# A change to a kernel

A Trainium2 kernel in Tile for eight cores. Each change is traced through the code before it is run; then its result is given, and at the end why.

## The inputs

From the reference program:

~~~python
D_MODEL = 1024
BATCH = 1
SEQ = 512
DEPTH = 2
CHUNK = 64
N_MIXERS = 2
N_LAYERS_A = (DEPTH + 1) // 2
N_LAYERS_B = DEPTH // 2
A_HEADS = 8
A_HEAD_DIM = 64
A_V_DIM = 2 * A_HEAD_DIM
Q_BLOCK = 128
T5_BUCKETS = 32
T5_MAX_DIST = 1024
B_HEADS = 16
B_HEAD_DIM = D_MODEL // B_HEADS
LEFT_CHUNKS = 8
BAND = (LEFT_CHUNKS + 1) * CHUNK
MAX_REL = 256
N_EXPERTS = 16
N_GROUPS = 4
E_PER_GROUP = N_EXPERTS // N_GROUPS
TOPK_GROUPS = 1
TOP_K = 2
D_FF_EXPERT = 512
NORM_EPS = 1e-6
NEG_INF = -1e30
kernel_name = "hybrid_diffattn_chunkattn_grouped_moe"
_drawn_inputs = setup_float32
def setup_float32(seed: int = 0) -> dict:
    key = jax.random.key(0)
    ks = jax.random.split(key, 24)
    D, F, E = D_MODEL, D_FF_EXPERT, N_EXPERTS
    nrm = lambda k, shape, s: jax.random.normal(k, shape, jnp.float32) * s
    gain = lambda k, shape: 1.0 + 0.02 * jax.random.normal(k, shape, jnp.float32)
    return {
        "x": nrm(ks[0], (BATCH, SEQ, D), 1.0),
        "c": nrm(ks[1], (BATCH, D), 1.0),
        "ada_w": nrm(ks[2], (DEPTH, D, 6 * D), 0.5 * D ** -0.5),
        "ada_b": nrm(ks[3], (DEPTH, 6 * D), 0.01),
        "norm_mix_g": gain(ks[4], (DEPTH, D)),
        "norm_ffn_g": gain(ks[5], (DEPTH, D)),
        "t5_bias": nrm(ks[6], (T5_BUCKETS, A_HEADS), 0.2),
        "a_w_qkv": nrm(ks[7], (N_LAYERS_A, D, 3 * D), D ** -0.5),
        "a_q_gain": gain(ks[8], (N_LAYERS_A, A_HEAD_DIM)),
        "a_k_gain": gain(ks[9], (N_LAYERS_A, A_HEAD_DIM)),
        "a_lambda": nrm(ks[10], (N_LAYERS_A, 4, A_HEAD_DIM), 0.1),
        "a_subln_g": gain(ks[11], (N_LAYERS_A, A_V_DIM)),
        "a_w_o": nrm(ks[12], (N_LAYERS_A, D, D), D ** -0.5),
        "b_w_qkv": nrm(ks[13], (N_LAYERS_B, D, 3 * D), D ** -0.5),
        "b_q_gain": gain(ks[14], (N_LAYERS_B, B_HEAD_DIM)),
        "b_k_gain": gain(ks[15], (N_LAYERS_B, B_HEAD_DIM)),
        "b_rel_bias": nrm(ks[16], (N_LAYERS_B, B_HEADS, 2 * MAX_REL + 1), 0.2),
        "b_w_o": nrm(ks[17], (N_LAYERS_B, D, D), D ** -0.5),
        "router_w": nrm(ks[18], (D, E), D ** -0.5),
        "router_bias": nrm(ks[19], (E,), 0.01),
        "moe_w_gate": nrm(ks[20], (DEPTH, E, D, F), D ** -0.5),
        "moe_w_up": nrm(ks[21], (DEPTH, E, D, F), D ** -0.5),
        "moe_w_down": nrm(ks[22], (DEPTH, E, F, D), F ** -0.5),
    }
def setup_float32(seed=0):
    import zlib
    import numpy as np
    out = dict(_drawn_inputs(seed))
    spreads = {}
    factors = {'norm_mix_g': 4.612,
     'a_q_gain': 7.605,
     'a_k_gain': 5.93,
     'a_subln_g': 3.519,
     'b_q_gain': 8.0,
     'b_k_gain': 8.0,
     'b_rel_bias': 4.97}
    for name, (base, spread) in spreads.items():
        noise = np.random.default_rng([zlib.crc32(name.encode()), seed]).standard_normal(out[name].shape)
        drawn = base * np.exp(spread * noise) if base else spread * noise
        out[name] = __import__('jax').numpy.asarray(drawn.astype(out[name].dtype))
    for name, factor in factors.items():
        out[name] = (out[name] * factor).astype(out[name].dtype)
    return out
def setup_inputs():
    return {k: jnp.asarray(v).astype(jnp.bfloat16) for k, v in setup_float32(0).items()}
~~~

## The kernel

This version passes the check below. Parts that the changes do not touch are left out, as marked.

~~~python
import math
import numpy as np
import ml_dtypes
import concourse.bass as bass
from concourse import mybir
ACT = mybir.ActivationFunctionType
ALU = mybir.AluOpType
AX = mybir.AxisListType
BF = mybir.dt.bfloat16
FH = mybir.dt.float16
FR = mybir.dt.float32r
F32 = mybir.dt.float32
G = [list(range(8))]
EPS = 1e-6
NEG = -1e30
ALLAX = ("core_a", "core_b", "hbm")
def input_shard_spec():
    return {
        "t5_bias": (None, ALLAX),
        "b_rel_bias": (None, ALLAX, None),
        "a_w_o": (None, None, "hbm"),
        "b_w_o": (None, None, "hbm"),
        "moe_w_gate": (None, ALLAX, None, None),
        "moe_w_up": (None, ALLAX, None, None),
        "moe_w_down": (None, ALLAX, None, None),
    }
def _bucket(rel):
    ret = 16 if rel > 0 else 0
    n = abs(rel)
    if n < 8:
        return ret + n
    large = 8 + int(np.float32(math.log(n / 8.0)) / np.float32(math.log(128.0)) * 8)
    return ret + min(large, 15)
def kernel(tc, ins, outs):
    nc = tc.nc
    out = outs[0]
    ins = {k: v[tuple(slice(None) for _ in v.shape)] for k, v in ins.items()}
    V, S, PE, GP, SP = nc.vector, nc.scalar, nc.tensor, nc.gpsimd, nc.sync
# ... lines 39 to 41 left out
    iota = np.tile(np.arange(1, 129, dtype=np.float32)[None], (128, 1))
# ... lines 43 to 61 left out
    r8_d = nc.inline_tensor(r8, name="rows8")
    pid = SP.partition_id()
    vecA_d = nc.dram_tensor("vecA_d", (1, 640), BF)
    vecB_d = nc.dram_tensor("vecB_d", (2, 640), BF)
    import contextlib
    with contextlib.ExitStack() as st:
        wp = st.enter_context(tc.tile_pool(name="weights", bufs=1))
        cp = st.enter_context(tc.tile_pool(name="consts", bufs=1))
        act = st.enter_context(tc.tile_pool(name="acts", bufs=1))
        work = st.enter_context(tc.tile_pool(name="work", bufs=2))
        small = st.enter_context(tc.tile_pool(name="small", bufs=4))
        ps = st.enter_context(tc.tile_pool(name="ps", bufs=1, space=bass.MemoryType.PSUM))
        def P1(name="one", dt=F32):
            return ps.tile([128, 512] if dt == F32 else [128, 1024], dt, tag="one", bufs=8, name=name)
        PEO = lambda: tc.manual_schedule(engines={mybir.EngineType.PE})
        def after(*instrs):
            es = contextlib.ExitStack()
            for x_ in instrs:
                es.enter_context(tc.issue_after(x_.ins))
            return es
        epst = cp.tile([128, 1], F32, name="epst")
        V.memset(epst[:], EPS)
# ... lines 84 to 86 left out
        cT = cp.tile([128, 8], BF, name="cT")
        SP.dma_start(out=cT[:], in_=ins["c"][0, :].rearrange("(p t) -> p t", t=8))
        adasrc = [ins["ada_w"][L].rearrange("(p t) n -> p t n", t=8) for L in range(2)]
        adaA = wp.tile([128, 8, 256], BF, tag="ada0", name="adaA")
        for m in range(2):
            SP.dma_start(out=adaA[:, :, m * 128:(m + 1) * 128], in_=adasrc[0][:, :, bass.ds(pid * 128 + m * 1024, 128)])
        def XH(shape, dt, name):
            return act.tile(shape, dt, tag="xh", bufs=4, name=name)
        xall0 = [XH([128, 2, 1024], BF, f"xall0_{i}") for i in range(2)]
        xsrc = ins["x"][0].rearrange("(b p) d -> p b d", p=128)
        wqkv = [wp.tile([128, 8, 384], BF, name=f"wqkv{L}") for L in range(2)]
        big = []
        hold = []
        def bdma(o, i):
            ins_ = SP.dma_start(out=o, in_=i)
            if len(big) >= 3:
                tc.add_manual_dep(ins_.ins, big[-3], mybir.DependencyInfo(mybir.DependencyClass.Sync, mybir.DependencyReason.DATA),
                                  reason="throttle")
            if hold:
                tc.add_manual_dep(ins_.ins, hold[0], mybir.DependencyInfo(mybir.DependencyClass.Sync, mybir.DependencyReason.DATA),
                                  reason="hold")
            big.append(ins_.ins.name)
            return ins_
        def load_qkv(L, f, ss_=(0, 1, 2)):
            src = ins[["a_w_qkv", "b_w_qkv"][L]][0].rearrange("(t p) n -> p t n", p=128)
            for s in ss_:
                f(wqkv[L][:, :, s * 128:(s + 1) * 128], src[:, :, bass.ds(pid * 128 + s * 1024, 128)])
        for i in range(2):
            SP.dma_start(out=xall0[i][:], in_=xsrc[:, 2 * i:2 * i + 2, :])
        load_qkv(0, lambda o, i: SP.dma_start(out=o, in_=i), (0, 1))
        vecs = cp.tile([44, 128], BF, name="vecs")
        vecg = cp.tile([5, 128], BF, name="vecg")
        S.dma_start(out=vecs[32:34, :], in_=ins["ada_b"][0, :].rearrange("(m q) -> m q", q=1024)[0:2, bass.ds(apid * 128, 128)])
        S.dma_start(out=vecs[0:16, :], in_=ins["norm_mix_g"].rearrange("l (t q) -> (l t) q", q=128))
        S.dma_start(out=vecs[16:32, :], in_=ins["norm_ffn_g"].rearrange("l (t q) -> (l t) q", q=128))
        S.dma_start(out=vecs[34:38, :], in_=ins["ada_b"][0, bass.ds(apid * 512 + 2048, 512)].rearrange("(j q) -> j q", q=128))
        S.dma_start(out=vecs[38:44, :], in_=ins["ada_b"][1, bass.ds(apid * 768, 768)].rearrange("(j q) -> j q", q=128))
        cbf = cp.tile([128, 7, 128], FH, name="cbft")
        GP.dma_start(out=cbf[:].rearrange("p a b -> p (a b)"), in_=cbf_d[:, :])
        ident, J, tri_t, blko, ones, ones128, iota_t = [cbf[:, i, :] for i in range(7)]
        identb = cp.tile([128, 128], BF, name="identb")
        V.tensor_copy(identb[:], ident)
        vdum = cp.tile([128, 1], FH, name="vdum")
        V.tensor_copy(vdum[:], iota_t[:, bass.ds(vpid, 1)])
        for i, nme in enumerate(["a_q_gain", "a_k_gain", "b_q_gain", "b_k_gain"]):
            GP.dma_start(out=vecg[i:i + 1, :].rearrange("a (r q) -> a r q", r=2),
                         in_=ins[nme][:, :].unsqueeze(1).to_broadcast([1, 2, 64]))
        GP.dma_start(out=vecg[4:5, :], in_=ins["a_subln_g"][:, :])
        t5 = cp.tile([32, 1], BF, name="t5")
        GP.dma_start(out=t5[:], in_=ins["t5_bias"][:, :])
        t5oh = cp.tile([32, 640], BF, name="t5oh_t")
        GP.dma_start(out=t5oh[:], in_=oh_d[:, :])
        vB = cp.tile([2, 640], BF, name="vB")
        GP.dma_start(out=vB[:, 255:640], in_=ins["b_rel_bias"][0, :, 0:385])
        r8t = cp.tile([8, 641], F32, name="r8t")
        GP.dma_start(out=r8t[:], in_=r8_d[:, :])
        ctab = cp.tile([128, 34], F32, name="ctab")
        lamt = cp.tile([128, 256], BF, name="lamt")
        rwb = cp.tile([128, 8, 16], BF, name="rwb")
        rbb = cp.tile([128, 16], BF, name="rbb")
        xres = act.tile([128, 512], BF, name="xres")
        def loads_small():
            SP.dma_start(out=ctab[:], in_=tab_d[bass.ds(pid, 1), :].to_broadcast([128, 34]))
            SP.dma_start(out=lamt[:], in_=ins["a_lambda"].rearrange("a l d -> a (l d)").to_broadcast([128, 256]))
            SP.dma_start(out=rwb[:], in_=ins["router_w"].rearrange("(t p) e -> p t e", p=128))
            SP.dma_start(out=rbb[:], in_=ins["router_bias"].unsqueeze(0).to_broadcast([128, 16]))
            SP.dma_start(out=xres[:], in_=ins["x"][0][bass.ds((pid // 2) * 128, 128), bass.ds((pid % 2) * 512, 512)])
        wo = [wp.tile([128, 8, 512], BF, name=f"wo{L}") for L in range(2)]
        def load_wo(L):
            src = ins[["a_w_o", "b_w_o"][L]][0].rearrange("(t p) n -> p t n", p=128)
            for h in range(2):
                bdma(wo[L][:, 4 * h:4 * h + 4, :], src[:, 4 * h:4 * h + 4, :])
        wg, wu, wd = [[], []], [[], []], [[], []]
        def load_moe(L):
            for e in range(2):
                wg[L].append(wp.tile([128, 8, 512], BF, tag=f"wg{e}", name=f"wg{L}{e}"))
                wu[L].append(wp.tile([128, 8, 512], BF, tag=(f"ada{e}" if L else f"wu0{e}"), name=f"wu{L}{e}"))
                wd[L].append(wp.tile([128, 4, 1024], BF, tag=f"wd{e}", name=f"wd{L}{e}"))
# ... lines 165 to 173 left out
        def loads_rest():
            adaB = wp.tile([128, 8, 512], BF, tag="ada1", name="adaB")
            for h in range(2):
                bdma(adaB[:, 4 * h:4 * h + 4, :], adasrc[0][:, 4 * h:4 * h + 4, bass.ds(pid * 512 + 2048, 512)])
            load_wo(0)
            load_moe(0)
            ada1 = wp.tile([128, 8, 768], BF, tag="ada0", name="ada1")
            for h in range(4):
                bdma(ada1[:, 2 * h:2 * h + 2, :], adasrc[1][:, 2 * h:2 * h + 2, bass.ds(pid * 768, 768)])
            load_qkv(1, bdma)
            load_wo(1)
            return adaB, ada1
        AGP = dict(repeat="R p f -> S p R f")
        A2P = dict(rearrange="R p S f -> S p R f")
        class coll:
            def __init__(self, *outs_):
                self.outs = outs_
            def __enter__(self):
                self.cm = tc.collective(replica_groups=G, shared_outs=[o for o in self.outs], sems=len(self.outs))
                self.cc = self.cm.__enter__()
                self.inc = {}
                return self
            def send(self, k, i, kw):
                self.inc[k] = self.cc.remote_dma_broadcast_einops(self.outs[k], i, remote_sem=self.cc.sems[k], **kw)
            def get(self, k):
                self.cc.wait_inc(self.cc.sems[k], self.inc[k], acquire=[self.outs[k]])
            def __exit__(self, *a):
                return self.cm.__exit__(*a)
        def AG(o, i, kw=AGP):
            with coll(o) as c_:
                c_.send(0, i, kw)
                c_.get(0)
        def A2A(o, i):
            AG(o, i, A2P)
        c32 = cp.tile([128, 8], F32, name="c32")
        V.tensor_copy(c32[:], cT[:])
        th = cp.tile([128, 8], F32, name="cth")
        S.activation(th[:], c32[:], ACT.Exp, scale=-1.0)
        silu = cp.tile([128, 8, 2], BF, name="siluc")
# ... lines 213 to 217 left out
        identf = cp.tile([128, 128], F32, name="identf")
        V.tensor_copy(identf[:], ident)
        vt = cp.tile([128, 44], F32, name="vtf")
        vg = cp.tile([128, 5], F32, name="vgf")
        def vec_T(dst, src, n):
            vp_ = P1("vt", BF)
            PE.transpose(vp_[:, 0:n], src[:], identb[0:n, 0:n])
            V.tensor_copy(dst[:], vp_[:, 0:n])
        def last(eng):
            return next(type("I", (), {"ins": i_}) for i_ in reversed(nc.cur_bb.bb.instructions) if i_.engine == eng.engine)
        def ada_mm(w, n, brow, name, pre=None):
            mp = P1("modps")
            for j in range(n):
                for t in range(8):
                    PE.matmul(mp[:, 2 * j:2 * j + 2], lhsT=w[:, t, j * 128:(j + 1) * 128], rhs=silu[:, t, :],
                              start=(t == 0), stop=(t == 7))
            if pre:
                pre(last(PE))
            mm = cp.tile([128, n], F32, name=name)
            V.tensor_reduce(mm[:], mp[:, 0:2 * n].rearrange("p (j s) -> p j s", s=2), AX.X, ALU.add)
            V.tensor_tensor(mm[:], mm[:], vt[:, brow:brow + n], ALU.add)
            ma = cp.tile([128, 8, n], F32, name=name + "all")
            AG(ma[:], mm[:])
            return ma
        def sync_dep(a, b):
            tc.add_manual_dep(a.ins, b.ins.name, mybir.DependencyInfo(mybir.DependencyClass.Sync, mybir.DependencyReason.DATA),
                              reason="order")
        def warm(n, pin=None, rhs=None, lhsT=None):
            wt = P1("warm")
            for k in range(n):
                mm = PE.matmul(wt[:], lhsT=identb[:] if lhsT is None else lhsT, rhs=wo[0][:, 0, :] if rhs is None else rhs,
                               start=True, stop=True)
                if k == 0 and pin is not None:
                    sync_dep(mm, pin)
        class M:
            pass
        MD = [M(), M()]
        def mods_mix(L, sh, sc):
            o = MD[L]
            o.sh1 = sh
            o.A1 = cp.tile([128, 8], F32, name=f"A1_{L}")
            V.scalar_tensor_tensor(o.A1[:], sc, 1.0, vt[:, 8 * L:8 * L + 8], ALU.add, ALU.mult)
        def mods_ffn(L, g1, sh2, sc2, g2):
            o = MD[L]
            o.sh2 = sh2
            o.A2 = cp.tile([128, 8], F32, name=f"A2_{L}")
            V.scalar_tensor_tensor(o.A2[:], sc2, 1.0, vt[:, 16 + 8 * L:24 + 8 * L], ALU.add, ALU.mult)
            def sel(src, name):
                r = cp.tile([128, 4], F32, name=name)
                V.tensor_scalar(r[:], src[:, 0:4], s0, None, ALU.mult)
                V.scalar_tensor_tensor(r[:], src[:, 4:8], s1, r[:], ALU.mult, ALU.add)
                return r
            rows = []
            for nm, src in (("g1", g1), ("g2", g2)):
                gs = sel(src, f"{nm}s{L}")
                dg = work.tile([128, 4, 128], FH, tag="b512", bufs=6, name="gdiag")
# ... lines 274 to 277 left out
                row = cp.tile([128, 512], F32, tag=f"{nm}row", name=f"{nm}row{L}")
# ... lines 279 to 282 left out
            Arw = cp.tile([128, 4, 16], F32, name=f"Arw{L}")
            V.tensor_tensor(Arw[:], rwsel[:], A2s[:].unsqueeze(2).to_broadcast([128, 4, 16]), ALU.mult)
            o.Ahl = cp.tile([128, 4, 2, 16], FH, name=f"Ahl{L}")
            V.tensor_copy(o.Ahl[:, :, 0, :], Arw[:])
            V.tensor_tensor(o.Ahl[:, :, 1, :], Arw[:], o.Ahl[:, :, 0, :], ALU.subtract)
            shl = cp.tile([128, 2, 8], FH, name=f"shl{L}")
# ... lines 289 to 295 left out
            o.off = cp.tile([128, 16], F32, name=f"off{L}")
            V.tensor_copy(o.off[:], op[:, 0:16])
        def pow_(o, i):
            S.activation(o, i, ACT.Ln, bias=epst[:])
            S.activation(o, o, ACT.Exp, scale=-0.5)
        blkr = cp.tile([128, 128], FR, name="blkr")
        V.tensor_copy(blkr[:], blko)
        ones128r = cp.tile([128, 128], FR, name="ones128r")
        V.tensor_copy(ones128r[:], ones128)
        def prep_tiles(L):
            o = MD[L]
            o.whi = act.tile([128, 8, 384], FH, tag="whi", name="whi")
            o.qsh = act.tile([8, 256], FR, tag="qsh", name="qsh")
            o.vsh = act.tile([128, 128], F32, tag="vsh", name="vsh")
        def prep_w(L):
            o, w = MD[L], wqkv[L]
            o.wlo = act.tile([128, 8, 256], FH, tag="xg", name="wlo") if L == 0 else None
            for t in range(8):
                if t % 2:
                    S.activation(o.whi[:, t, 0:256], w[:, t, 0:256], ACT.Copy, scale=o.A1[:, t:t + 1])
                else:
                    V.tensor_scalar(o.whi[:, t, 0:256], w[:, t, 0:256], o.A1[:, t:t + 1], None, ALU.mult)
            for t in range(8):
                if L and t % 2:
                    V.tensor_scalar(o.whi[:, t, 256:384], w[:, t, 256:384], o.A1[:, t:t + 1], None, ALU.mult)
                else:
                    S.activation(o.whi[:, t, 256:384], w[:, t, 256:384], ACT.Copy, scale=o.A1[:, t:t + 1])
            if L == 0:
                for t in range(8):
                    V.scalar_tensor_tensor(o.wlo[:, t, :], w[:, t, 0:256], o.A1[:, t:t + 1], o.whi[:, t, 0:256],
                                           ALU.mult, ALU.subtract)
        def prep_sh(L):
            o, w = MD[L], wqkv[L]
            shb = small.tile([128, 8], FH, tag="shbq", name="shbq")
            V.tensor_copy(shb[:], o.sh1)
            sp = P1("shps")
            for t in range(8):
                PE.matmul(sp[:, 0:384], lhsT=shb[:, t:t + 1].to_broadcast([128, 128]), rhs=w[:, t, :], start=(t == 0), stop=(t == 7))
            V.tensor_scalar(o.qsh[:], sp[0:8, 0:256], r8t[:, 640:641], None, ALU.mult)
            V.tensor_copy(o.vsh[:], sp[:, 256:384])
        def stats(ms):
            lnv = small.tile([128, 4], F32, tag="lnv", name="lnv")
            S.activation(lnv[:], ms, ACT.Ln, bias=epst[:])
            se = small.tile([128, 2, 4], F32, tag="se", name="se")
            S.activation(se[:, 0, :], lnv[:], ACT.Exp, scale=0.5)
            V.tensor_scalar(se[:, 1, :], ms, EPS, EPS, ALU.add, ALU.mult)
            rstd = small.tile([128, 4], F32, tag="rstdc", name="rstdc")
            S.activation(rstd[:], lnv[:], ACT.Exp, scale=-0.5)
            rp = P1("rowps")
            PE.matmul(rp[0:8, 0:128], lhsT=se[:].rearrange("p k b -> p (k b)"), rhs=identf[:], start=True, stop=True)
            rows = act.tile([8, 4, 128], FR, tag="rows", name="rows")
            V.tensor_tensor(rows[:], rp[0:8, 0:128].unsqueeze(1).to_broadcast([8, 4, 128]),
                            r8t[:, 0:512].rearrange("p (b f) -> p b f", b=4), ALU.mult)
            return rstd, rows[:].rearrange("p b f -> p (b f)")
        def qkv(L, xT, torder, ms, side=None, st_after=()):
            o = MD[L]
            qps = [P1("qps"), P1("kps")]
            vpb = [P1("vps0"), P1("vps1")]
            v = act.tile([128, 4, 128], FH, tag="v", name="v")
            nrm = []
            for g in range(2):
# ... lines 357 to 362 left out
                if g == 0:
                    with after(*st_after):
                        rstd, rows = stats(ms)
            if L == 0:
                prep_sh(0)
            def vproj(b):
                vp = vpb[b // 2][:, (b % 2) * 128:(b % 2) * 128 + 128]
                for t in torder:
                    PE.matmul(vp, lhsT=xT(t, b), rhs=o.whi[:, t, 256:384], start=(t == torder[0]), stop=(t == torder[-1]))
            def fin(s):
                if L == 0:
                    for t in torder:
                        PE.matmul(qps[s][:], lhsT=o.wlo[:, t, s * 128:(s + 1) * 128], rhs=xT(t), start=False, stop=False)
                PE.matmul(qps[s][:], lhsT=o.qsh[:, s * 128:(s + 1) * 128], rhs=rows, start=False, stop=True)
                sq = work.tile([128, 512], FR, tag="f512", bufs=4, name="sq")
                S.activation(sq[:], qps[s][:], ACT.Square)
                return sq
            def norm(s, sq):
                sp = P1("ssps")
                PE.matmul(sp[:], lhsT=blkr[:], rhs=sq[:], start=True, stop=False)
                PE.matmul(sp[:], lhsT=ones8r[:], rhs=rows, start=False, stop=True)
                rs = work.tile([128, 512], F32, tag="f512", bufs=4, name="rs")
                S.activation(rs[:], sp[:], ACT.Ln)
                S.activation(rs[:], rs[:], ACT.Exp, scale=-0.5)
                qn = act.tile([128, 512], F32 if L == 0 else FH, tag=f"qn{s}", name=f"qn{s}")
                V.scalar_tensor_tensor(qn[:], qps[s][:], (qg[L][:], kg[L])[s], rs[:], ALU.mult, ALU.mult)
                nrm.append(qn)
# ... lines 390 to 404 left out
        def attention(L, qn, kn, v):
            o2 = act.tile([128, 4, 2, 128], FH, tag="o2", name="o2")
            op = P1("oTps")
            ST = {}
            def score(i):
                K = (i + 1) * 128
                nmax = small.tile([128, 2], F32, tag="nmax", name="nmax")
                p = work.tile([128, 2, 512], FH, tag="p", bufs=3, name="p")
                sums = small.tile([128, 2], F32, tag="sums", name="sums")
                dg = work.tile([128, 2, 128], FH, tag="pdiag", bufs=4, name="pdiag")
                r = small.tile([128, 2], F32, tag="rr", name="rr")
# ... lines 416 to 429 left out
            NM = 1 if L == 0 else 2
            def A(i):
                K = (i + 1) * 128
                p, dg = ST[i]
                aTs = []
                for n in range(NM):
# ... lines 436 to 440 left out
                    aT = work.tile([128, 512], FH, tag="b512", bufs=6, name="aT")
# ... lines 442 to 447 left out
            def B(i):
# ... lines 449 to 457 left out
                if L == 0:
                    sq = work.tile([128, 128], FR, tag="sqi", bufs=2, name="sqi")
# ... lines 460 to 464 left out
            def C(i):
                if L:
                    return
                oi = op[:, i * 128:(i + 1) * 128]
                sp = P1("ssps")
                PE.matmul(sp[:, 0:128], lhsT=ones128r[:], rhs=ST[i][:], start=True, stop=True)
                rs = work.tile([128, 128], F32, tag="rsi", bufs=2, name="rsi")
                pow_(rs[:], sp[:, 0:128])
                V.scalar_tensor_tensor(o2[:, i, 0, :], oi, sub[:], rs[:], ALU.mult, ALU.mult)
                V.tensor_copy(o2[:, i, 1, :], o2[:, i, 0, :])
# ... lines 475 to 500 left out
            oall = act.tile([128, 8, 128], FH, tag="oall", name="oall")
            A2A(oall[:], o2[:].rearrange("p b h f -> p (b h) f"))
            return oall
        def proj(L, oall, xr):
            o = MD[L]
            x2 = act.tile([128, 512], F32, tag="x2f", name="x2f")
            x2b = act.tile([128, 2, 256], FH, tag="x2b", name="x2b")
            pk = small.tile([128, 17], F32, tag="pk", name="pk")
            hls = []
            yp2 = [P1(f"yps{c}") for c in range(2)]
            for c in range(2):
                for h in range(8):
                    PE.matmul(yp2[c][:, 0:256], lhsT=oall[:, h, :], rhs=wo[L][:, h, c * 256:c * 256 + 256], start=(h == 0), stop=(h == 7))
            for c in range(2):
                cs = slice(c * 256, c * 256 + 256)
                yp = yp2[c]
                tmp = work.tile([128, 256], F32, tag="f512", bufs=4, name="xtmp")
                V.tensor_tensor(tmp[:], yp[:, 0:256], o.g1row[:, cs], ALU.mult)
                V.tensor_tensor(x2[:, cs], tmp[:], xr[:, cs], ALU.add)
                tp = P1("x2tps")
                for j in range(2):
                    PE.transpose(tp[:, j * 128:(j + 1) * 128], x2[:, c * 256 + j * 128:c * 256 + (j + 1) * 128], identf[:])
                hl = work.tile([128, 2, 2, 128], FH, tag="b512", bufs=6, name="x2hl")
                S.copy(hl[:, 0, :, :].rearrange("p a b -> p (a b)"), tp[:, 0:256])
                V.tensor_tensor(hl[:, 1, :, :].rearrange("p a b -> p (a b)"), tp[:, 0:256],
                                hl[:, 0, :, :].rearrange("p a b -> p (a b)"), ALU.subtract)
                hls.append(hl)
                S.copy(x2b[:, c, :], x2[:, cs])
            jnk = work.tile([128, 512], BF, tag="b512", bufs=6, name="jnk")
            S.activation(jnk[:], x2[:], ACT.Square, scale=1 / 32.0, accum_out=pk[:, 16:17])
            lp_ = P1("lgps")
            for c in range(2):
                for j in range(2):
                    J_ = 2 * c + j
                    PE.matmul(lp_[:, 0:32], lhsT=hls[c][:, 0, j, :], rhs=o.Ahl[:, J_, :, :].rearrange("p a b -> p (a b)"),
                              start=(J_ == 0), stop=False, skip_group_check=True)
                    PE.matmul(lp_[:, 0:16], lhsT=hls[c][:, 1, j, :], rhs=o.Ahl[:, J_, 0, :],
                              start=False, stop=(J_ == 3), skip_group_check=True)
            V.tensor_reduce(pk[:, 0:16], lp_[:, 0:32].rearrange("p (s e) -> p e s", s=2), AX.X, ALU.add)
            warm(8)
            pka = small.tile([128, 8, 17], F32, tag="pka", bufs=1, name="pka")
            x2all = [XH([128, 8, 256], FH, f"x2all{c}") for c in range(2)]
            with coll(pka[:], x2all[0][:], x2all[1][:]) as c_:
                c_.send(0, pk[:], AGP)
                c_.send(1, x2b[:, 0, :], AGP)
                c_.send(2, x2b[:, 1, :], AGP)
                for k in range(3):
                    c_.get(k)
            return x2, x2all, pka
        def route(L, pka):
            o = MD[L]
            def T(shape, name, dt=F32):
                return small.tile(shape, dt, tag=name, bufs=1, name=name)
            pv = pka[:].rearrange("p (b h) c -> p b h c", h=2)
            lg = T([128, 4, 17], "lg")
            warm(5, V.tensor_tensor(lg[:], pv[:, :, 0, :], pv[:, :, 1, :], ALU.add))
            rstd = T([128, 4], "rstd")
            pow_(rstd[:], lg[:, :, 16])
            z = T([128, 4, 16], "z")
            V.tensor_tensor(z[:], lg[:, :, 0:16], rstd[:].unsqueeze(2).to_broadcast([128, 4, 16]), ALU.mult)
            V.scalar_tensor_tensor(z[:], z[:], -80.0, o.off[:].unsqueeze(1).to_broadcast([128, 4, 16]), ALU.max, ALU.add)
            S.activation(z[:], z[:], ACT.Exp, scale=-1.0)
# ... lines 563 to 565 left out
            nrstd = T([128, 4], "nrstd")
            V.tensor_scalar(nrstd[:], rstd[:], -1.0, None, ALU.mult)
            sel = T([128, 4, 16], "sel")
            V.tensor_tensor(sel[:], sco[:], rb[:].unsqueeze(1).to_broadcast([128, 4, 16]), ALU.add)
# ... lines 570 to 602 left out
            V.reciprocal(den[:], den[:])
            gsel = T([128, 4, 2], "gsel")
            V.tensor_tensor(gsel[:], wv[:, :, bass.ds(vpid * 2, 2)], den[:].unsqueeze(2).to_broadcast([128, 4, 2]), ALU.mult)
            pp = P1("posps")
            ppv = pp[:, 0:8].rearrange("p (b e) -> p b e", e=2)
            for b in range(4):
                for b2 in range(b + 1):
                    PE.matmul(ppv[:, b, :], lhsT=(tri_t if b2 == b else ones), rhs=mk[:, b2, :], start=(b2 == 0), stop=(b2 == b))
            for b in range(4):
                PE.matmul(pp[:, 8:10], lhsT=ones, rhs=mk[:, b, :], start=(b == 0), stop=(b == 3))
            warm(4)
            posm = T([128, 4, 2], "posm")
            V.tensor_tensor(posm[:], ppv, mk[:], ALU.mult)
            o.cnt = T([128, 1], "cnt", mybir.dt.int32)
            V.tensor_reduce(o.cnt[:], pp[:, 8:10], AX.X, ALU.max)
            return (rstd, nrstd), gsel, posm
        TORD = (0, 1, 4, 5, 2, 3, 6, 7)
        def moe(L, x2all, rstd, gsel, posm):
            o = MD[L]
            rstd, nrstd = rstd
            def onehot(P, posm):
                for b in range(4):
                    for e in range(2):
                        if b * 2 + e >= 6:
                            ta = work.tile([128, 128], FH, tag="rsi", bufs=2, name="ohabs")
                            S.activation(ta[:], iota_t, ACT.Abs, scale=-1.0, bias=posm[:, b, e:e + 1])
                            S.activation(P[:, b, e, :], ta[:], ACT.Relu, scale=nrstd[:, b:b + 1], bias=rstd[:, b:b + 1])
                        else:
                            V.tensor_scalar(P[:, b, e, :], iota_t, posm[:, b, e:e + 1], rstd[:, b:b + 1], ALU.is_equal, ALU.mult)
            def slots(P, posm, eng, scr=None):
                Pg = act.tile([128, 4, 2, 128], FH, tag="E", name="Pg")[:] if scr is None else scr[1]
                Gm = act.tile([128, 2, 4, 128], FH, tag="Gm", name="Gm")[:] if scr is None else scr[2]
                xg = act.tile([128, 8, 256], FH, tag="xg", name="xg")
                for n, t in enumerate(TORD):
                    if n % 2 == 0:
                        gp = P1("gps")
                    src = gp[:, (n % 2) * 256:(n % 2) * 256 + 256]
                    c = (t % 4) // 2
                    for b in range(4):
                        PE.matmul(src, lhsT=x2all[c][:, 2 * b + t // 4, (t % 2) * 128:(t % 2) * 128 + 128],
                                  rhs=P[:, b, :, :].rearrange("p e s -> p (e s)"), start=(b == 0), stop=(b == 3))
                    if n % 2 == 1:
                        V.tensor_scalar(xg[:, t, :], src, o.A2[:, t:t + 1], o.sh2[:, t:t + 1], ALU.mult, ALU.add)
                    else:
                        S.activation(xg[:, t, :], src, ACT.Identity, bias=o.sh2[:, t:t + 1], scale=o.A2[:, t:t + 1])
                for b in range(4):
                    for e in range(2):
                        eng.tensor_scalar(Pg[:, b, e, :], iota_t, posm[:, b, e:e + 1], gsel[:, b, e:e + 1], ALU.is_equal, ALU.mult)
                o.xg_done = last(V)
                def ffmm(w, e):
                    fp = P1("ffn")
                    for f in range(4):
                        for t in TORD:
                            PE.matmul(fp[:, f * 128:(f + 1) * 128], lhsT=w[e][:, t, f * 128:(f + 1) * 128],
                                      rhs=xg[:, t, e * 128:(e + 1) * 128], start=(t == 0), stop=(t == 7))
                    return fp
                sg = []
                for e in range(2):
                    gp = ffmm(wg[L], e)
                    th_ = work.tile([128, 512], F32, tag="f512", bufs=4, name="thh")
# ... lines 663 to 667 left out
                    sg.append(th_)
                with after(last(PE)):
                    gtp = P1("gtps", FH)
                    for e in range(2):
                        for b in range(4):
                            PE.transpose(gtp[:, (e * 4 + b) * 128:(e * 4 + b + 1) * 128], Pg[:, b, e, :], ident)
                V.tensor_copy(Gm.rearrange("p e b s -> p (e b s)"), gtp[:])
                hes = []
                for e in range(2):
                    up = ffmm(wu[L], e)
                    he = work.tile([128, 4, 128], FH, tag="b512", bufs=6, name="he")
# ... lines 679 to 681 left out
                for e in range(2):
                    he = hes[e]
                    y = work.tile([128, 2, 512], FH, tag="p", bufs=3, name="y")
                    for h in range(2):
# ... lines 686 to 689 left out
                        if h:
                            S.copy(y[:, 1, :], yp[:])
                        else:
                            V.tensor_copy(y[:, 0, :], yp[:])
                    ys.append(y)
                for c in range(2):
                    for b in range(4):
                        sp_ = P1("scat")
                        for h in range(2):
                            for e in range(2):
                                PE.matmul(sp_[:, h * 256:(h + 1) * 256], lhsT=Gm[:, e, b, :], rhs=ys[e][:, h, c * 256:(c + 1) * 256],
                                          start=(e == 0), stop=(e == 1))
                        o_ = part[c][:, 2 * b:2 * b + 2, :].rearrange("p h f -> p (h f)")
                        if scr is not None:
                            V.tensor_tensor(o_, sp_[:], o_, ALU.add)
                        elif b % 2:
                            S.copy(o_, sp_[:])
                        else:
                            V.tensor_copy(o_, sp_[:])
                o.scat_done = last(PE)
            P0 = act.tile([128, 4, 2, 128], FH, tag="P", name="P")
            onehot(P0, posm)
            nmax = nc.values_load(o.cnt[0:1, 0:1], min_val=0, max_val=512,
                                  skip_runtime_bounds_check_because="a count of at most 512 tokens")
            part = [act.tile([128, 8, 256], FH, tag=f"part{c}", name=f"part{c}") for c in range(2)]
            if L == 0:
                mods_mix(1, mC[:, 0:8], mC[:, 8:16])
                prep_tiles(1)
            with tc.If(nmax > 128, preferred_fallthrough_block=False) as cmp:
                slots(P0, posm, GP)
                s1_, s2_ = XH([128, 2, 1024], FH, "ovP"), XH([128, 1024], FH, "ovG")
                P, Pg = [s1_[:, u, :].rearrange("p (b e s) -> p b e s", b=4, e=2) for u in range(2)]
                Gm = s2_[:].rearrange("p (e b s) -> p e b s", b=4, e=2)
                pk_ = small.tile([128, 4, 2], F32, tag="posk", bufs=1, name="posk")
                V.tensor_copy(pk_[:], posm[:])
                with tc.For_i(1, (nmax + 127) // 128, 1):
                    V.tensor_scalar(pk_[:], pk_[:], -128.0, None, ALU.add)
                    onehot(P, pk_)
                    slots(P, pk_, V, (P, Pg, Gm))
                if L == 0:
                    prep_w(1)
                    prep_sh(1)
            with cmp.Else():
                slots(P0, posm, GP)
                if L == 0:
                    with after(o.xg_done):
                        prep_w(1)
                    with after(o.scat_done):
                        prep_sh(1)
            return part
        def reduce_mm(rec):
            zps = []
            for c in range(2):
                zp = P1("zps")
                for r in range(8):
                    PE.matmul(zp[:, 0:256], lhsT=ident, rhs=rec[c][:, r, :], start=(r == 0), stop=(r == 7))
                zps.append(zp)
            return zps
        def reduce_c(L, zp, c):
            o = MD[L]
            tmp = work.tile([128, 256], F32, tag="f512", bufs=4, name="xtmp")
            V.tensor_tensor(tmp[:], zp[:, 0:256], o.g2row[:, c * 256:(c + 1) * 256], ALU.mult)
            return tmp
        def startup(mmA):
            vec_T(vt, vecs, 44)
# ... lines 755 to 757 left out
        vA = cp.tile([1, 640], BF, name="vA")
# ... lines 759 to 761 left out
        V.tensor_copy(vB[:, 0:255], vB[:, 255:256].to_broadcast([2, 255]))
        xT0 = [XH([128, 4, 512], BF, f"xT0_{i}") for i in range(2)]
        for t2 in range(4):
            tp = P1("xtps", BF)
            for b in range(4):
                for k in range(2):
                    t = 2 * t2 + k
                    PE.transpose(tp[:, k * 512 + b * 128:k * 512 + (b + 1) * 128],
                                 xall0[b // 2][:, b % 2, t * 128:(t + 1) * 128], identb[:])
            if t2 == 0:
                d_ = []
                load_qkv(0, lambda o, i: d_.append(SP.dma_start(out=o, in_=i)), (2,))
                sync_dep(d_[0], last(PE))
                with after(d_[0]):
                    loads_small()
            dst = xT0[t2 // 2][:, 2 * (t2 % 2):2 * (t2 % 2) + 2, :].rearrange("p a f -> p (a f)")
            if t2 % 2:
                S.copy(dst, tp[:])
            else:
                V.tensor_copy(dst, tp[:])
        def xTa(t, b=None):
            v_ = xT0[t // 4]
            return v_[:, t % 4, :] if b is None else v_[:, t % 4, b * 128:(b + 1) * 128]
        warm(3, rhs=xT0[0][:, 2, :])
        prep_tiles(0)
        prep_w(0)
        whi_done = last(V)
        xt_done = last(S)
        SP.dma_start(out=vecA_d[:, :], in_=vA[:])
        SP.dma_start(out=vecB_d[:, :], in_=vB[:])
        def toep(name, d, row):
            b = cp.tile([128, 512], BF, name=name)
            base = d[row:row + 1, 0:640]
            SP.dma_start(out=b[:], in_=bass.AP(base.tensor, base.offset, [[1, 128], [1, 512]]))
            GP.memset(b[64:128, 448:512], NEG)
            return b
        btA = toep("btA", vecA_d, 0)
        bias = [[btA, btA], [toep("btB0", vecB_d, 0), toep("btB1", vecB_d, 1)]]
        ss = cp.tile([128, 4], F32, name="ss0")
        with after(xt_done):
            for b in range(4):
                jnk = work.tile([128, 1024], BF, tag="p", bufs=3, name="jnk0")
                S.activation(jnk[:], xall0[b // 2][:, b % 2, :], ACT.Square, scale=1 / 32.0, accum_out=ss[:, b:b + 1])
        st0 = after(whi_done)
        st0.__enter__()
        vec_T(vg, vecg, 5)
        ones8r = cp.tile([8, 128], FR, name="ones8r")
        V.tensor_copy(ones8r[:], r8t[:, 512:640])
        qg = [cp.tile([128, 1], F32, name=f"qg{L}") for L in range(2)]
        for L in range(2):
            V.tensor_scalar(qg[L][:], vg[:, 2 * L:2 * L + 1], 0.125, None, ALU.mult)
        kg = [vg[:, 1:2], vg[:, 3:4]]
        sub = cp.tile([128, 1], F32, name="sub")
        V.tensor_scalar(sub[:], vg[:, 4:5], 0.8, None, ALU.mult)
        lp = cp.tile([128, 2, 64], F32, name="lp")
        lv = lamt[:].rearrange("p (a b d) -> p a b d", a=2, b=2)
        V.tensor_tensor(lp[:], lv[:, :, 0, :], lv[:, :, 1, :], ALU.mult)
        ls = cp.tile([128, 2], F32, name="ls")
        V.tensor_reduce(ls[:], lp[:], AX.X, ALU.add)
        S.activation(ls[:], ls[:], ACT.Exp)
        nlam = cp.tile([128, 1], F32, name="nlam")
# ... lines 823 to 826 left out
        with after(whi_done):
            rw = cp.tile([128, 8, 16], F32, name="rw")
            V.tensor_copy(rw[:], rwb[:])
            rb = cp.tile([128, 16], F32, name="rb")
            V.tensor_copy(rb[:], rbb[:])
            s0, s1 = ctab[:, 0:1], ctab[:, 1:2]
            rwsel = cp.tile([128, 4, 16], F32, name="rwsel")
# ... lines 834 to 836 left out
        qn, kn, v = qkv(0, xTa, tuple(range(8)), ss[:],
                        lambda: mods_ffn(0, mB[:, 0:8], mB[:, 8:16], mB[:, 16:24], mB[:, 24:32]), (whi_done,))
        oall = attention(0, qn, kn, v)
        with after(last(V)):
            maC = ada_mm(ada1, 6, 38, "mod1")
        mC = maC[:].rearrange("p r j -> p (r j)")
        x2, x2all, pka = proj(0, oall, xres)
        rstd, gsel, posm = route(0, pka)
        part = moe(0, x2all, rstd, gsel, posm)
        x3 = act.tile([128, 512], F32, tag="x3f", name="x3f")
        x3b = act.tile([128, 2, 256], FH, tag="x3b", name="x3b")
        rec = [XH([128, 8, 256], FH, f"rec{c}") for c in range(2)]
        x3T = act.tile([128, 2, 256], FH, tag="x3T", name="x3T")
        sk = small.tile([128, 1], F32, tag="sk", name="sk")
        ska = small.tile([128, 8, 1], F32, tag="ska", name="ska")
        xT1 = [XH([128, 8, 256], FH, f"xT1_{c}") for c in range(2)]
        with coll(rec[0][:], rec[1][:], xT1[0][:], ska[:], xT1[1][:]) as c_:
            for c in range(2):
                c_.send(c, part[c][:], A2P)
            for c in range(2):
                c_.get(c)
            with PEO():
                zps = reduce_mm(rec)
                for c in range(2):
                    cs = slice(c * 256, (c + 1) * 256)
# ... lines 862 to 867 left out
                    V.tensor_copy(x3T[:, c, :], tp[:, 0:256])
                    c_.send(2 * c + 2, x3T[:, c, :], AGP)
            jnk = work.tile([128, 512], BF, tag="b512", bufs=6, name="jnk")
            S.activation(jnk[:], x3[:], ACT.Square, scale=1 / 32.0, accum_out=sk[:])
            c_.send(3, sk[:], AGP)
            for k in range(2, 5):
                c_.get(k)
        ms1 = small.tile([128, 4], F32, tag="ms1", name="ms1")
        skv = ska[:].rearrange("p (b h) c -> p b (h c)", h=2)
        V.tensor_tensor(ms1[:], skv[:, :, 0], skv[:, :, 1], ALU.add)
        def xTb(t, b=None):
            v_ = xT1[(t % 4) // 2][:].rearrange("p (b h) (j f) -> p b h j f", h=2, j=2)
            if b is None:
                return v_[:, :, t // 4, t % 2, :]
            return v_[:, b, t // 4, t % 2, :]
        qn, kn, v = qkv(1, xTb, TORD, ms1[:],
                        lambda: mods_ffn(1, mC[:, 16:24], mC[:, 24:32], mC[:, 32:40], mC[:, 40:48]))
        oall = attention(1, qn, kn, v)
        x2, x2all, pka = proj(1, oall, x3)
        rstd, gsel, posm = route(1, pka)
        part = moe(1, x2all, rstd, gsel, posm)
        xo = act.tile([128, 2, 256], BF, tag="x3b", name="xo")
        rec = [XH([128, 8, 256], FH, f"rec{c}") for c in range(2)]
        oa = [XH([128, 8, 256], BF, f"oa{c}") for c in range(2)]
        with coll(rec[0][:], rec[1][:], oa[0][:], oa[1][:]) as c_:
            for c in range(2):
                c_.send(c, part[c][:], A2P)
            for c in range(2):
                c_.get(c)
            zps = reduce_mm(rec)
            for c in range(2):
                tmp = reduce_c(1, zps[c], c)
                V.tensor_tensor(xo[:, c, :], tmp[:], x2[:, c * 256:(c + 1) * 256], ALU.add)
                c_.send(2 + c, xo[:, c, :], AGP)
            for c in range(2):
                c_.get(2 + c)
        osrc = out[0].rearrange("(b p) (h c f) -> p b h c f", p=128, h=2, c=2)
        for c in range(2):
            for h in range(2):
                (SP, S)[h].dma_start(out=osrc[:, :, h, c, :], in_=oa[c][:].rearrange("p (b h) f -> p b h f", h=2)[:, :, h, :])
~~~

## The check

Each version is built for the chip and then run in the instruction-level simulator with its race detector on. The run must end, and the outputs must be finite and agree with the reference within bounds. A version can fail by a data race, a semaphore race, a deadlock, NaN or inf, wrong values, a read of memory that it has not written, or a refusal by the build. The simulator fills memory that was never written with NaN and refuses most reads of bytes that still belong to an earlier tile. Tile gives a tile its slot at its first write; tiles of one tag take their slots in the order in which the code first writes them, while other ready work may be reordered; a deadlock over slots is found when the kernel is built.

## Change 1, to the kernel above

~~~diff
--- before.py
+++ after.py
@@ -188,7 +188,10 @@
         class coll:
             def __init__(self, *outs_):
                 self.outs = outs_
+            cc = None
             def __enter__(self):
+                if self.cc:
+                    return self
                 self.cm = tc.collective(replica_groups=G, shared_outs=[o for o in self.outs], sems=len(self.outs))
                 self.cc = self.cm.__enter__()
                 self.inc = {}
@@ -617,7 +620,7 @@
             V.tensor_reduce(o.cnt[:], pp[:, 8:10], AX.X, ALU.max)
             return (rstd, nrstd), gsel, posm
         TORD = (0, 1, 4, 5, 2, 3, 6, 7)
-        def moe(L, x2all, rstd, gsel, posm):
+        def moe(L, x2all, rstd, gsel, posm, outs_):
             o = MD[L]
             rstd, nrstd = rstd
             def onehot(P, posm):
@@ -629,7 +632,7 @@
                             S.activation(P[:, b, e, :], ta[:], ACT.Relu, scale=nrstd[:, b:b + 1], bias=rstd[:, b:b + 1])
                         else:
                             V.tensor_scalar(P[:, b, e, :], iota_t, posm[:, b, e:e + 1], rstd[:, b:b + 1], ALU.is_equal, ALU.mult)
-            def slots(P, posm, eng, scr=None):
+            def slots(P, posm, eng, scr=None, done=None):
                 Pg = act.tile([128, 4, 2, 128], FH, tag="E", name="Pg")[:] if scr is None else scr[1]
                 Gm = act.tile([128, 2, 4, 128], FH, tag="Gm", name="Gm")[:] if scr is None else scr[2]
                 xg = act.tile([128, 8, 256], FH, tag="xg", name="xg")
@@ -706,6 +709,8 @@
                             S.copy(o_, sp_[:])
                         else:
                             V.tensor_copy(o_, sp_[:])
+                    if done:
+                        done(c)
                 o.scat_done = last(PE)
             P0 = act.tile([128, 4, 2, 128], FH, tag="P", name="P")
             onehot(P0, posm)
@@ -715,6 +720,10 @@
             if L == 0:
                 mods_mix(1, mC[:, 0:8], mC[:, 8:16])
                 prep_tiles(1)
+            cblk = coll(*outs_)
+            c_ = cblk.__enter__()
+            def send(c):
+                c_.send(c, part[c][:], A2P)
             with tc.If(nmax > 128, preferred_fallthrough_block=False) as cmp:
                 slots(P0, posm, GP)
                 s1_, s2_ = XH([128, 2, 1024], FH, "ovP"), XH([128, 1024], FH, "ovG")
@@ -726,17 +735,19 @@
                     V.tensor_scalar(pk_[:], pk_[:], -128.0, None, ALU.add)
                     onehot(P, pk_)
                     slots(P, pk_, V, (P, Pg, Gm))
+                for c in range(2):
+                    send(c)
                 if L == 0:
                     prep_w(1)
                     prep_sh(1)
             with cmp.Else():
-                slots(P0, posm, GP)
+                slots(P0, posm, GP, done=send)
                 if L == 0:
                     with after(o.xg_done):
                         prep_w(1)
                     with after(o.scat_done):
                         prep_sh(1)
-            return part
+            return cblk
         def reduce_mm(rec):
             zps = []
             for c in range(2):
@@ -842,7 +853,6 @@
         mC = maC[:].rearrange("p r j -> p (r j)")
         x2, x2all, pka = proj(0, oall, xres)
         rstd, gsel, posm = route(0, pka)
-        part = moe(0, x2all, rstd, gsel, posm)
         x3 = act.tile([128, 512], F32, tag="x3f", name="x3f")
         x3b = act.tile([128, 2, 256], FH, tag="x3b", name="x3b")
         rec = [XH([128, 8, 256], FH, f"rec{c}") for c in range(2)]
@@ -850,9 +860,7 @@
         sk = small.tile([128, 1], F32, tag="sk", name="sk")
         ska = small.tile([128, 8, 1], F32, tag="ska", name="ska")
         xT1 = [XH([128, 8, 256], FH, f"xT1_{c}") for c in range(2)]
-        with coll(rec[0][:], rec[1][:], xT1[0][:], ska[:], xT1[1][:]) as c_:
-            for c in range(2):
-                c_.send(c, part[c][:], A2P)
+        with moe(0, x2all, rstd, gsel, posm, (rec[0][:], rec[1][:], xT1[0][:], ska[:], xT1[1][:])) as c_:
             for c in range(2):
                 c_.get(c)
             with PEO():
@@ -885,13 +893,10 @@
         oall = attention(1, qn, kn, v)
         x2, x2all, pka = proj(1, oall, x3)
         rstd, gsel, posm = route(1, pka)
-        part = moe(1, x2all, rstd, gsel, posm)
         xo = act.tile([128, 2, 256], BF, tag="x3b", name="xo")
         rec = [XH([128, 8, 256], FH, f"rec{c}") for c in range(2)]
         oa = [XH([128, 8, 256], BF, f"oa{c}") for c in range(2)]
-        with coll(rec[0][:], rec[1][:], oa[0][:], oa[1][:]) as c_:
-            for c in range(2):
-                c_.send(c, part[c][:], A2P)
+        with moe(1, x2all, rstd, gsel, posm, (rec[0][:], rec[1][:], oa[0][:], oa[1][:])) as c_:
             for c in range(2):
                 c_.get(c)
             zps = reduce_mm(rec)
~~~

### Trace

1. The hunks, in order.
 - `coll` gains `cc = None`, and `__enter__` returns early on a second entry.
 - `moe` takes `outs_`.
 - `slots` takes `done`.
 - `slots` calls `done(c)` after each half `c` of `part` is written.
 - `moe` opens `cblk = coll(*outs_)` before the `tc.If` and defines `send(c)`.
 - The If branch sends both halves after its `For_i`. The Else branch passes `done=send`. `moe` returns `cblk`.
 - In both layers the call to `moe` moves into the `with` line, below the `tile()` calls, and the two sends there go away.
 - Touched: the tag "xh" (`bufs=4`), `ska`, and the collective semaphores (five for layer 0, four for layer 1).

2. Does the second `__enter__` open a second collective? On the second call `if self.cc: return self` comes after the first call's `self.cc = self.cm.__enter__()`, so the `with` on the returned `cblk` reuses the open one. `__exit__` then runs once, through the same `self.cm`. The code that uses `AG` makes a new `coll` each time, where `cc` is the class's None. This closes, provided the object from `cm.__enter__()` is truthy; the code calls methods on it, so it is not None.

3. Are the names bound? `part` is assigned in `moe` before `slots(P0, ...)` is called, and `send` is defined before both branches. `rec`, `xT1` and `ska` come from `XH` and `small.tile` calls above the `with` line. The later code reads `rec`, never `part`, so dropping the return of `part` leaves no dangling name.

4. Does `part[c]` go out before it is complete? In Else, `done(c)` stands after the loop `for b in range(4)`, which writes `part[c][:, 2b:2b+2, :]`, so heads 0..7 of that half are written. In If, the first `slots(P0, posm, GP)` has no `done`, and each overflow trip adds into `o_` with `V.tensor_tensor(o_, sp_[:], o_, ALU.add)`. The sends follow the loop. Tile orders the send's read after these writes.

5. Do the two sends confuse `self.inc`? Python traces both branches, so `send(0, ...)` is recorded twice and `inc[0]` keeps the Else one. Shape and semaphore index are identical in both branches, and only one branch runs on a core. The printed lines give no reason for the increments to differ. How the builder counts a send under `tc.If` is not printed, so nothing is rested on it.

6. Does `with after(o.scat_done)` still name a PE instruction? `o.scat_done = last(PE)` searches for the last instruction of PE's engine, and the sends add no matmul or transpose. `o.xg_done` is set before the scatter. Both are unaffected.

7. Other tags: `xo` has tag "x3b" with one slot, and the second `tile()` call still precedes only a later write. Slots go by first write, so the moved calls alone change nothing there. `ska` is a 32-byte tile of tag "ska" with four slots and one user.

8. The "xh" tag. In bytes per partition: `x2all0`, `x2all1`, `rec0`, `rec1`, `xT1_0`, `xT1_1` are 8·256·2 = 4096 each; `ovP` is 4096 and `ovG` 2048. There are four slots. Which are live when `cblk.__enter__()` runs in layer 0? `x2all[0]` and `x2all[1]` were received in `proj`. Their readers are the matmuls `lhsT=x2all[c][:, 2 * b + t // 4, ...]` in `slots`, all within the If, its loop, and the Else. So two slots are held across the entry.

9. What does the entry itself need? `tc.collective(..., shared_outs=[o for o in self.outs], sems=len(self.outs))` names `rec[0]`, `rec[1]`, `xT1[0]`, `ska` and `xT1[1]` at once. These are the landing buffers for other cores' `remote_dma_broadcast_einops`. A core may be written by a peer as soon as it has told peers it is ready, so each shared output must own its slot at that entry. Four of the five are "xh" tiles: 4 + 2 live = 6 against 4 slots.

10. Could the old layout have had the same need? There the entry stood after `moe`, when all readers of `x2all`, `ovP` and `ovG` had been issued. Those slots could be released, and `rec` plus `xT1` took exactly four. The old count fits the tag; the moved entry does not.

11. Could the wait resolve by reordering? `rec0` and `rec1` can take the two slots left by earlier tiles. `xT1_0` and `xT1_1` then need the slots of `x2all`, freed only after the matmuls inside the If/Else. The sends inside that block need the opened collective, and the If is a discrete unit whose instructions do not interleave with those outside. So the block waits on the entry, and the entry waits on the block. A cycle.

12. Is the overflow branch a second obstacle? `ovP` and `ovG` are first written inside the If, after the entry, while all four slots would be held by the collective's outputs until their readers after the If. That adds two more tiles with no slot, and the code is traced even when no core overflows.

13. Could a slot instead be taken only at each `send`? Then `ovP` and `ovG` would take the two free slots, be released after the `For_i`, and pass to `rec`; `xT1` would follow after the If. That reading would balance. It would, however, leave a peer on the Else path sending into a `rec` whose slot on an overflowing core still holds `ovP`, so shared outputs have to be claimed before the ready signal. The claim at entry is the stronger reading of `shared_outs`.

14. Layer 1 repeats the count: `rec0`, `rec1`, `oa0`, `oa1` are four "xh" tiles, opened while that layer's `x2all` pair is unread. Again 6 against 4.

15. Partly left out are `moe`, `slots` and `load_moe`; the lines that decide this count are printed. The sends' data order and names close. The slot cycle at the early entry is met first, when the kernel is built, on every schedule. The forecast is a deadlock over "xh" slots; the residual doubt is the moment at which `shared_outs` claims its slots.

Verdict before the run: it deadlocks (chance of passing: 13 in 100).

### Result

The version deadlocked.

~~~text
concourse.bass_interp.DeadlockException: Deadlock detected!
Tile xT1_0_1008 (needed by I-1037, InstRemoteDMABroadcastHostgenTriggerAnt from kernel.py::196) is waiting for a slot of tag 'xh' of pool 'acts' (bufs=4); all of that tag's slots are held by rec0_1003, rec1_1004, x2all0_902, x2all1_903.
Tile xT1_1_1009 (needed by I-1037, InstRemoteDMABroadcastHostgenTriggerAnt from kernel.py::196) is waiting for a slot of tag 'xh' of pool 'acts' (bufs=4); all of that tag's slots are held by rec0_1003, rec1_1004, x2all0_902, x2all1_903.
If the tiles on a line above must be live at the same time, raise bufs= for their tag or give some of them another tag.
Core 0, ins I-1039, BassTileConditionalBlock from kernel.py::727 deadlocked waiting for instruction I-1037, InstRemoteDMABroadcastHostgenTriggerAnt from kernel.py::196 to complete in instruction I-1039
Core 0, ins I-2010, InstRemoteWaitInc from kernel.py::202 deadlocked waiting for instruction I-1661, InstRemoteDMABroadcastHostgenTriggerAnt from kernel.py::200 to complete in instruction I-2010
Core 0, ins I-2010, InstRemoteWaitInc from kernel.py::202 deadlocked waiting for instruction I-1955, InstRemoteDMABroadcastHostgenTriggerAnt from kernel.py::200 to complete in instruction I-2010
Core 0, ins I-2010, InstRemoteWaitInc from kernel.py::202 deadlocked waiting for instruction I-1037, InstRemoteDMABroadcastHostgenTriggerAnt from kernel.py::196 to start in instruction I-2010
Core 0, ins I-2011, InstRemoteWaitInc from kernel.py::202 deadlocked waiting for instruction
~~~

## Trying a fix

Steps 9 to 12 found it: the entry I-1037 wants xT1_0_1008 and xT1_1_1009 while x2all0_902, x2all1_903, rec0_1003 and rec1_1004 hold all four "xh" slots. The conditional I-1039 waits for I-1037. Step 12's overflow scratch and step 14's layer 1 need a cure too.

~~~diff
--- before.py
+++ after.py
@@ -727,7 +727,6 @@
             with tc.If(nmax > 128, preferred_fallthrough_block=False) as cmp:
                 slots(P0, posm, GP)
-                s1_, s2_ = XH([128, 2, 1024], FH, "ovP"), XH([128, 1024], FH, "ovG")
-                P, Pg = [s1_[:, u, :].rearrange("p (b e s) -> p b e s", b=4, e=2) for u in range(2)]
-                Gm = s2_[:].rearrange("p (e b s) -> p e b s", b=4, e=2)
+                P, Pg = [act.tile([128, 4, 2, 128], FH, tag=f"qn{u}", name=f"ovP{u}")[:] for u in range(2)]
+                Gm = act.tile([128, 2, 4, 128], FH, tag="oall", name="ovG")[:]
                 pk_ = small.tile([128, 4, 2], F32, tag="posk", bufs=1, name="posk")
                 V.tensor_copy(pk_[:], posm[:])
@@ -861,7 +860,8 @@
         ska = small.tile([128, 8, 1], F32, tag="ska", name="ska")
         xT1 = [XH([128, 8, 256], FH, f"xT1_{c}") for c in range(2)]
-        with moe(0, x2all, rstd, gsel, posm, (rec[0][:], rec[1][:], xT1[0][:], ska[:], xT1[1][:])) as c_:
+        with moe(0, x2all, rstd, gsel, posm, (rec[0][:], rec[1][:])) as c_:
             for c in range(2):
                 c_.get(c)
+        with coll(xT1[0][:], ska[:], xT1[1][:]) as c_:
             with PEO():
                 zps = reduce_mm(rec)
@@ -875,9 +875,9 @@
                         PE.transpose(tp[:, j * 128:(j + 1) * 128], x3b[:, c, j * 128:(j + 1) * 128], ident)
                     V.tensor_copy(x3T[:, c, :], tp[:, 0:256])
-                    c_.send(2 * c + 2, x3T[:, c, :], AGP)
+                    c_.send(2 * c, x3T[:, c, :], AGP)
             jnk = work.tile([128, 512], BF, tag="b512", bufs=6, name="jnk")
             S.activation(jnk[:], x3[:], ACT.Square, scale=1 / 32.0, accum_out=sk[:])
-            c_.send(3, sk[:], AGP)
-            for k in range(2, 5):
+            c_.send(1, sk[:], AGP)
+            for k in range(3):
                 c_.get(k)
         ms1 = small.tile([128, 4], F32, tag="ms1", name="ms1")
@@ -897,14 +897,15 @@
         rec = [XH([128, 8, 256], FH, f"rec{c}") for c in range(2)]
         oa = [XH([128, 8, 256], BF, f"oa{c}") for c in range(2)]
-        with moe(1, x2all, rstd, gsel, posm, (rec[0][:], rec[1][:], oa[0][:], oa[1][:])) as c_:
+        with moe(1, x2all, rstd, gsel, posm, (rec[0][:], rec[1][:])) as c_:
             for c in range(2):
                 c_.get(c)
+        with coll(oa[0][:], oa[1][:]) as c_:
             zps = reduce_mm(rec)
             for c in range(2):
                 tmp = reduce_c(1, zps[c], c)
                 V.tensor_tensor(xo[:, c, :], tmp[:], x2[:, c * 256:(c + 1) * 256], ALU.add)
-                c_.send(2 + c, xo[:, c, :], AGP)
+                c_.send(c, xo[:, c, :], AGP)
             for c in range(2):
-                c_.get(2 + c)
+                c_.get(c)
         osrc = out[0].rearrange("(b p) (h c f) -> p b h c f", p=128, h=2, c=2)
         for c in range(2):
~~~

The early entry claims only rec, so two rec and two x2all tiles fill "xh". The second entry stands after the conditional, when x2all is free. Overflow scratch takes the idle qn0, qn1 and oall slots, 2048 bytes each, so no space is added. Remaining risks are a late reader in a left-out line and the sends inside the arms, which the first deadlock may have hidden. The slot count closes in both layers. Chance of passing: 72 in 100.

The patched version passed the check.

The patched version passed, so in each layer the early entry now finds its slots; it was not run on a chip. The patch cures the fault. The sends of `part` stay early, but `xT1`, `ska` and `oa` open in a second collective per layer, one more exchange of ready signals than one collective needs. No run tested the move of the overflow tiles to "qn0", "qn1" and "oall" alone. That no left-out line reads the earlier tiles of those tags later was a guess when the patch was written.

## Why change 1 failed

The rule, which the message bears out, is that every shared output that is an SBUF tile holds its slot before the collective's opening trigger can run. A slot whose tile was already written before a conditional block and has its last readers inside that block is not free until that block has run, so an opening that the block's sends depend on cannot use it. Before the change the opening stood after `moe`, so the readers of `x2all` were already ahead of it.

On a chip. The build stops while the instructions are being ordered, so no program exists and nothing reaches a chip.

The trace in hindsight. Steps 8 to 11 decided it and hold. The result settles step 13's doubt: the slots are claimed at the opening. Step 5 left open how sends under `tc.If` are counted. Steps 12 and 14 named further shortages that the message does not reach, and no run tested them alone; the patched version has neither, as it opens `oa` after the conditional block and moves the overflow tiles to other tags. Step 4 has a wrong label: the "heads 0..7" of `part` are four token blocks times two column halves.

To carry over. When a collective is opened before a conditional block that sends through it, count the tiles of each tag that its shared outputs claim at the opening, together with tiles already written whose last readers lie inside that block or after it, against `bufs`.
